# A change to a kernel

A Trainium2 kernel in raw Bass. Each change is traced through the code before it is run; then its result is given, and at the end why.

## The inputs

From the reference program:

~~~python
D_MODEL = 1024
BATCH = 1
SEQ = 512
DEPTH = 1
GRID_W = 64
HEAD_DIM = 64
RWKV_HEADS = 8
RWKV_WIDTH = RWKV_HEADS * HEAD_DIM
DECAY_RANK = 64
ICLR_RANK = 64
GATE_RANK = 128
NA_HEADS = 8
NA_WIDTH = NA_HEADS * HEAD_DIM
NA_MAX_WIN_ROWS = 8
NA_WIN_COLS = 16
N_GROUPS = 4
EXPERTS_PER_GROUP = 8
N_EXPERTS = N_GROUPS * EXPERTS_PER_GROUP
D_EXPERT = 256
TOP_K_IN_GROUP = 2
RMS_EPS = 1e-6
GN_EPS = 64e-5
NEG_INF = -1e30
RWKV_COLS = 3 * RWKV_WIDTH + 2 * DECAY_RANK + 2 * ICLR_RANK + GATE_RANK
NA_COLS = 3 * NA_WIDTH
GATE_COLS = 2 * D_MODEL
IN_COLS = RWKV_COLS + NA_COLS + GATE_COLS
RWKV_SPLITS = (RWKV_WIDTH, 2 * RWKV_WIDTH, 3 * RWKV_WIDTH,
               3 * RWKV_WIDTH + DECAY_RANK, 3 * RWKV_WIDTH + 2 * DECAY_RANK,
               3 * RWKV_WIDTH + 2 * DECAY_RANK + ICLR_RANK,
               3 * RWKV_WIDTH + 2 * DECAY_RANK + 2 * ICLR_RANK)
IN_SPLITS = (RWKV_COLS, RWKV_COLS + NA_WIDTH, RWKV_COLS + 2 * NA_WIDTH, RWKV_COLS + 3 * NA_WIDTH)
def setup_inputs(seed=0):
    out = dict(first_inputs(seed))
    for name, value in second_inputs(seed + 1).items():
        if name != "x":
            out[name + "_2"] = value
    return out
def setup_inputs(seed=0):
    import zlib
    import numpy as np
    out = dict(_drawn_inputs(seed))
    spreads = {}
    factors = {'lnx_b': 6.333,
     'q_gain': 6.386,
     'k_gain': 5.107,
     'rpb': 3.18,
     'b_gate': 8.0,
     'b_router_group': 21.745,
     'b_router_expert': 3.629,
     'hy_conv_b_2': 3.984,
     'hy_f_b1_2': 2.867,
     'hy_sin_freq_2': 4.491,
     'gla_b_a_2': 8.0,
     'gla_norm_g_2': 6.554,
     'gdn_norm_g_2': 4.825,
     'lnx_g': 2.834,
     'norm2_g_2': 3.01,
     'hy_f_b2_2': 4.564}
    for name, (base, spread) in spreads.items():
        noise = np.random.default_rng([zlib.crc32(name.encode()), seed]).standard_normal(out[name].shape)
        drawn = base * np.exp(spread * noise) if base else spread * noise
        out[name] = __import__('jax').numpy.asarray(drawn.astype(out[name].dtype))
    for name, factor in factors.items():
        out[name] = (out[name] * factor).astype(out[name].dtype)
    return out
~~~

## The kernel

This version passes the check below. Parts that the changes do not touch are left out, as marked.

~~~python
from contextlib import ExitStack
import numpy as np
import concourse.bass as bass
from concourse import mybir
F32 = mybir.dt.float32
U32 = mybir.dt.uint32
F32R = mybir.dt.float32r
ACT = mybir.ActivationFunctionType
ALU = mybir.AluOpType
AX = mybir.AxisListType
P = 128
D = 1024
DB = D // P
T = 512
NT = T // P
CTX = 256
T2 = CTX + T
NT2 = T2 // P
GRID_W = 64
RH, HD = 8, 64
RW = RH * HD
RB = RW // P
NE = 32
PAIRS, SLOTS = NE // 2, 64
RING = 6
UNIT = 1024
MOE_RING = 24
RMS_EPS, GN_EPS, L2_EPS = 1e-6, 64e-5, 1e-12
DECAY = float(np.exp(-0.5))
NO_ROW = 4095
MG = 6
HY_C = 256
NFREQ = 512
GLA_H, GLA_DK, GLA_DV = 4, 48, 96
GDN_H, GDN_D = 4, 96
VW = 384
def table(*items):
    at, out = 0, {}
# ... lines 39 to 42 left out
CONST, N_CONST = table(("ident", P), ("ones", P), ("ones64", P), ("attn_f", 2 * P), ("attn_b", 2 * P),
                       ("eye64", 64), ("lv64_f", 6 * 64), ("lv64_b", 6 * 64))
COL, N_COL = table(("norm1_g", 8), ("mu_prev", 15), ("mu_next", 15), ("a0_f", 4), ("a0_b", 4),
# ... lines 46 to 54 stand in the diff
STREAM, N_UNITS = table(("heads", 27), ("gate", 16), ("o", 8), ("out", 8),
                        ("moe", NE * 6), ("mix", 31),
# ... lines 57 to 59 left out
        self.sem, self.base, self.n = sem, 0, 0
    def up(self, by=1):
        self.n += by
        return by
    def at(self, n):
        assert self.base + n > 0
        return self.base + n
# ... lines 67 to 69 left out
class Core:
    def __init__(self, nc, dram, ctx):
        self.nc, self.dram, self.ctx = nc, dram, ctx
        self.signals, self.spare, self.names, self.place, self.made = {}, [], {}, {}, 0
        self.ring = self.sb("ring", [P, RING, UNIT])
        self.landed = [ctx.enter_context(nc.semaphore(f"unit_landed{s}")) for s in range(RING)]
# ... lines 76 to 78 left out
        self.cols = self.sb("cols", [P, N_COL])
        self.xT, self.A, self.B = (self.sb(n, [P, DB, T]) for n in ("xT", "wide_a", "wide_b"))
        self.silu_c = self.sb("silu_c", [P, DB, 2])
        self.mod = self.sb("mod", [P, 48, 2])
        self.gain = self.sb("gain", [P, 3, DB])
        self.ps = ctx.enter_context(nc.psum_tensor("ps", [P, 8, 512], F32))
    def sb(self, name, shape, ctx=None, dt=F32, side=None):
        self.names[name] = n = self.names.setdefault(name, 0) + 1
        x = (ctx or self.ctx).enter_context(self.nc.sbuf_tensor(f"{name}_{n}" if n > 1 else name, shape, dt, side=side))
# ... lines 88 to 96 stand in the diff
            self.made += 0 if old else 1
            self.signals[name] = self.spare.pop() if old else Signal(self.ctx.enter_context(self.nc.semaphore(f"{name}_{self.made}")))
        return self.signals[name]
# ... lines 100 to 102 left out
    def stage_end(self):
        for s in self.signals.values():
            s.base, s.n = s.base + s.n, 0
    def c(self, name):
        a, n = CONST[name]
        return self.const[:, a:a + n]
    def col(self, name, i=0, p0=0, p1=P):
        a, n = COL[name]
        return self.cols[p0:p1, a + i:a + i + 1]
    def stream(self, sp, units):
        end = min(self.taken_at_stage + units + RING, N_UNITS)
        while self.issued < end:
# ... lines 115 to 117 left out
            sp.dma_start(self.ring[:, u % RING, :], self.dram["stream"][u]).then_inc(self.landed[u % RING], 16)
# ... lines 119 to 129 left out
    def block(self):
        self.taken_at_stage = self.taken
        return self.nc.Block()
class Split:
    def __init__(self, k, st, n=2):
        self.k, self.n = k, n
        self.hi, self.lo = (k.sb("weights_" + x, [P, n, UNIT], st, F32R) for x in ("hi", "lo"))
# ... lines 137 to 140 left out
    def round(self, act, i):
        w, landed, full = self.unit(i)
        act.wait_ge(landed, full)
        if i >= self.n:
            act.wait_ge(self.done.sem, self.done.at(i - self.n + 1))
        act.copy(self.hi[:, i % self.n, :], w).then_inc(self.cast.sem, self.cast.up())
    def rest(self, eng, i):
        eng.wait_ge(self.cast.sem, self.cast.at(i + 1))
        eng.tensor_tensor(self.lo[:, i % self.n, :], self.unit(i)[0], self.hi[:, i % self.n, :], ALU.subtract).then_inc(self.k.used, 1)
# ... lines 150 to 160 left out
class Norm:
    def __init__(self, k, st, bank, n=T, name="rms", store=None):
        self.k, self.bank, self.tiles, self.n = k, bank, n // P, n
        self.sq, self.r = (k.sb(name + "_sq", [P, 3, n], st), k.sb(name + "_r", [P, P], st)) if store is None else store
        self.squared, self.added, self.summed, self.rooted, self.inverted, self.spread_done = (
            k.sig(f"{name}_{x}") for x in ("squared", "added", "summed", "rooted", "inverted", "spread"))
    def square(self, act, b, x):
        if b >= 3:
            act.wait_ge(self.added.sem, self.added.at(b - 2))
        act.activation(self.sq[:, 1 + b % 2 if b else 0, :], x, ACT.Square).then_inc(self.squared.sem, self.squared.up())
    def add(self, dve, b):
        dve.wait_ge(self.squared.sem, self.squared.at(b + 1))
        if b > 1:
            dve.wait_ge(self.added.sem, self.added.at(b - 1))
        dve.tensor_tensor(self.sq[:, 0, :], self.sq[:, 0, :], self.sq[:, 1 + b % 2, :], ALU.add).then_inc(self.added.sem, self.added.up())
    def sum(self, pe):
# ... lines 177 to 180 left out
        mm.then_inc(self.summed.sem, self.summed.up())
    def root(self, act, eps=RMS_EPS):
        rows = slice(0, 32 * self.tiles)
        act.wait_ge(self.summed.sem, self.summed.at(1))
        act.activation(self.r[rows, :], self.k.ps[rows, self.bank, 0:P], ACT.Sqrt, scale=1.0 / D, bias=eps).then_inc(
            self.rooted.sem, self.rooted.up())
# ... lines 187 to 190 left out
    def spread(self, pe):
        rows = 32 * self.tiles
# ... lines 193 to 211 left out
def stage_heads(k, h, rT, rkT, rvT, lora, yT, scaled_x, raw, sq, std, root):
    units = HEAD_UNITS
    with ExitStack() as st:
# ... lines 215 to 223 left out
        stat = k.sb("na_stat", [P, 3, 32], st)
        norm = Norm(k, st, 6, store=(lora, root))
        with k.block() as block:
            x_in, got = [k.sig(f"x_landed{i}") for i in range(4)], k.sig("load")
            h_scaled, h_rounded, h_rested = (k.sig(x) for x in ("h_scaled", "h_rounded", "h_rested"))
            kept, scaled, shifted = k.sig("kept"), k.sig("scaled"), k.sig("shifted")
            squared, summed, rooted, normed, chain = (k.sig(x) for x in ("squared", "summed", "rooted", "normed", "chain_v"))
# ... lines 231 to 233 left out
            t_ready, pt_copied, o_ready, y_copied = (k.sig(x) for x in ("t_ready", "pt_copied", "o_ready", "y_copied"))
# ... lines 235 to 353 left out
                def root(n):
                    act.wait_ge(summed.sem, summed.at(n + 1))
                    if n >= 2:
                        act.wait_ge(normed.sem, normed.at(n - 1))
                    f = 1.0 / HD if n % 2 else 1.0
                    act.activation(std[:, n % 2, :], k.ps[:, 6, :], ACT.Sqrt, scale=f, bias=f * HD * RMS_EPS).then_inc(rooted.sem, rooted.up())
# ... lines 360 to 509 left out
            def _(pool):
                pool.dma_start(mask[:, :], k.dram["na_mask"]).then_inc(rel_in.sem, rel_in.up(16))
                for p in range(4):
                    if p >= 2:
                        pool.wait_ge(biased.sem, biased.at(8 * (p - 1)))
                    pool.dma_start(rel[:, p % 2, :, :], k.dram["rel"][p]).then_inc(rel_in.sem, rel_in.up(16))
                    pool.wait_ge(rel_in.sem, rel_in.at(16 * (p + 2)))
                    v = rel[:, p % 2, :, :]
                    pool.tensor_tensor(v, v, mask[:, :].unsqueeze(1).broadcast_to([P, 2, NA_COLS]), ALU.add).then_inc(masked.sem, masked.up())
            @block.sync
            def _(sp):
                for i in range(4):
                    sp.dma_start(k.xT[:, 2 * i:2 * i + 2, :], k.dram["xT"][:, 2 * i:2 * i + 2, :]).then_inc(x_in[i].sem, x_in[i].up(16))
                sp.dma_start(k.const[:, :], k.dram["const"]).then_inc(got.sem, got.up(16))
                sp.dma_start(k.cols[:, :], k.dram["cols"]).then_inc(got.sem, got.up(16))
                k.stream(sp, len(units))
# ... lines 526 to 531 left out
        self.k, self.bank = k, bank
        self.XX = k.sb(name + "_XX", [P, 2, 8, 2, 64], st)
        self.M, self.Y = k.sb(name + "_M", [P, 8, 64], st), k.sb(name + "_Y", [P, 8, 64], st)
        self.masked, self.first, self.turned, self.y_ready, self.y_copied, self.z_ready, self.updated = (
            k.sig("inv_" + x) for x in ("masked", "first", "turned", "y_ready", "y_copied", "z_ready", "updated"))
# ... lines 537 to 601 left out
TASKS = [("f", 0), ("b", 3), ("f", 1), ("b", 2), ("f", 2), ("b", 1), ("f", 3), ("b", 0)]
def stage_core(k, row, up, hsum, lora, kT, rT, kkT, vt, bonus, y):
    N = len(TASKS)
# ... lines 605 to 992 left out
        sq = k.sb("kk_sq", [P, RB, T], s2)
# ... lines 994 to 1006 left out
                    sp.dma_start(row[:, i, :], k.dram["rows"][:, a:a + n].broadcast_to([P, n])).then_inc(got.sem, got.up(16))
                sp.wait_ge(got.sem, got.at(80))
            @block.scalar
            def _(act):
                act.activation(lora[:, 0, :], lora[:, 0, :], ACT.Tanh).then_inc(squashed.sem, squashed.up())
                act.activation(lora[:, 2, :], lora[:, 2, :], ACT.Sigmoid).then_inc(squashed.sem, squashed.up())
                for b in range(RB):
                    act.wait_ge(scaled.sem, scaled.at(b + 1))
                    act.activation(sq[:, b, :], kkT[:, b, :], ACT.Square).then_inc(squared.sem, squared.up())
                for b in range(RB):
                    act.wait_ge(summed.sem, summed.at(b + 1))
                    act.activation(sq[:, b, :], k.ps[:, b, :], ACT.Sqrt, bias=L2_EPS).then_inc(rooted.sem, rooted.up())
            @block.tensor
            def _(pe):
                for b in range(RB):
                    pe.wait_ge(squared.sem, squared.at(b + 1))
                    pe.matmul(k.ps[:, b, :], k.c("ones64"), sq[:, b, :], start=True, stop=True).then_inc(summed.sem, summed.up())
                for t in range(NT):
                    for b in range(RB):
                        mm = pe.transpose(k.ps[:, 4 + t, b * P:(b + 1) * P], vT[:, b, t * P:(t + 1) * P], k.c("ident"))
                    mm.then_inc(v_ready.sem, v_ready.up())
# ... lines 1028 to 1047 left out
    y, sq = yaT, kkT
# ... lines 1049 to 1054 left out
        stat = k.sb("gn_stat", [P, 2, NT * RH], st)
        w = Split(k, st, 3)
        wm, part = k.sb("w_mod", [P, 4, UNIT], st), k.sb("mod_part", [P, 2, UNIT], st)
# ... lines 1058 to 1179 left out
                        act.dma_start(br, k.dram["rows"][:, a:a + n_row].broadcast_to([P, n_row])).then_inc(wr_in.sem, wr_in.up(16))
# ... lines 1181 to 1296 left out
            def _(sp):
                a, n = MAT["g_up"]
                sp.dma_start(g_up, k.dram["mats"][:, a:a + n]).then_inc(got.sem, got.up(16))
                for i, name in enumerate(("lnx_g", "lnx_b")):
                    a, n = ROW[name]
                    sp.dma_start(row[:, i, :], k.dram["rows"][:, a:a + n].broadcast_to([P, n])).then_inc(got.sem, got.up(16))
                sp.dma_start(k.xT[:, :, :], k.dram["xT"]).then_inc(x_in.sem, x_in.up(16))
                k.stream(sp, 32)
        k.stage_end()
    return norm, (consts[:, 0:12], br, consts[:, 12:12 + MAT["slot_vals"][1]], consts[:, 12 + MAT["slot_vals"][1]:])
def mod_sums(k, pe, rows, bank=7):
    for m in range(DB * len(rows)):
        mm = pe.matmul(k.ps[:, bank, m:m + 1], rows[m // DB][:, m % DB * P:(m % DB + 1) * P], k.c("ones")[:, 0:1], start=True, stop=True)
    return mm
# ... lines 1311 to 1321 left out
        before = k.sb("hot_before", [P, NT + 1, NE], st)
# ... lines 1323 to 1465 left out
            def _(pool):
                pool.memset(rows[:, :, :], 0.0).then_inc(filled.sem, filled.up())
# ... lines 1468 to 1785 left out
        ready, done, chain = k.sig("y_ready"), k.sig("x_done"), k.sig("chain_v")
        @block.tensor
        def _(pe):
            for b in range(DB):
                for t in range(NT):
                    mm = pe.transpose(k.ps[:, b, t * P:(t + 1) * P], acc[:, t, b * P:(b + 1) * P], k.c("ident"))
                mm.then_inc(ready.sem, ready.up())
            norm.sum(pe)
            norm.spread(pe)
        @block.scalar
        def _(act):
            for b in range(DB):
                act.wait_ge(done.sem, done.at(b + 1))
                norm.square(act, b, k.xT[:, b, :])
            norm.root(act)
# ... lines 1801 to 1816 left out
MIX_UNITS = [("misc", 0), ("k", 0), ("hy", 0), ("k", 1), ("hy", 1), ("k", 2), ("hy", 2), ("k", 3), ("hy", 3),
# ... lines 1818 to 1830 left out
def stage_mixer_in(k, h, hc, u_hy, gq, gk, gv, g_gate, dq, dk, dv, d_gate, aT, gt, la, ldec, beta, room, gain, shift):
    units, N = MIX_UNITS, len(MIX_UNITS)
    flat = k.xT[:, :, :].rearrange("p b t -> p (b t)")
    tv, tc = (flat[:, 2 * T2 * i:2 * T2 * (i + 1)].rearrange("p (i t) -> p i t", t=T2) for i in range(2))
    sq = flat[:, 4 * T2:5 * T2]
    sp1 = g_gate.rearrange("p b t -> p (b t)").rearrange("p (c n) -> p c n", n=256)
    with ExitStack() as st:
        w = Split(k, st)
        a2 = k.sb("gla_a2", [P, 256], st)
        row = k.sb("gate_rows", [P, 512 + 16], st)
        root, picks = d_gate[:, 2, :], d_gate[:, 1, 0:64]
        pre = d_gate[:, 1, 64:64 + 24 * NT2].rearrange("p (i c n) -> p i c n", i=3, n=8)
        scaled_x = room[:, 0:DB * T].rearrange("p (b t) -> p b t", t=T)
        with k.block() as block:
# ... lines 1845 to 1976 left out
                            act.wait_ge(side_ready.sem, side_ready.at(turned("gv", b - 2)))
# ... lines 1978 to 2037 left out
                    act.activation(dst, src, ACT.Copy if kind == "gv" else ACT.Silu).then_inc(side_a.sem, side_a.up())
# ... lines 2039 to 2065 left out
            def _(dve):
                def leave(i):
# ... lines 2068 to 2070 left out
                    if kind in CONV:
# ... lines 2072 to 2074 left out
                        for n, (dst, src, seg) in enumerate(parts):
                            d = dst.rearrange("p (s x) -> p s x", s=seg)
                            s = src.rearrange("p (s x) -> p s x", s=seg)
                            L = s.shape[2]
# ... lines 2079 to 2094 left out
                            dve.wait_ge(side_ready.sem, side_ready.at(turned("gv", b - 2)))
# ... lines 2096 to 2180 left out
            def _(pool):
                pool.memset(root[:, :], 1.0).then_inc(blank_r.sem, blank_r.up())
                pool.memset(picks[:, :], 0.0).then_inc(blank_r.sem, blank_r.up())
                pool.wait_ge(blank_r.sem, blank_r.at(2))
                pool.memset(picks[:, 31:32], 1.0).then_inc(blank_r.sem, blank_r.up())
# ... lines 2186 to 2190 left out
                sp.dma_start(row[:, 0:512], k.dram["rows"][:, a:a + n].broadcast_to([P, n])).then_inc(got.sem, got.up(16))
                a, n = ROW["a_log"][0], 16
                sp.dma_start(row[:, 512:528], k.dram["rows"][:, a:a + n].broadcast_to([P, n])).then_inc(got.sem, got.up(16))
                sp.dma_start(k.dram["x_mid"], k.xT[:, :, :]).then_inc(saved.sem, saved.up(16))
# ... lines 2195 to 2213 left out
        wm, total = [wide[:, i, :] for i in range(3)], wide[:, 3, :]
        orders = [(u[:, 2:4, :], u[:, 0:2, :]), (u[:, 4:6, :], yT)]
        src = u[:, 0:2, :]
# ... lines 2217 to 2240 left out
                    sp.dma_start(wm[n % 3], k.dram["w_mod"][3 * DB + n]).then_inc(mod_in[n % 3].sem, mod_in[n % 3].up(16))
# ... lines 2242 to 2398 left out
                    dve.tensor_tensor(k.mod[:, a:a + DB, 0], k.ps[:, 0 if i else 2, 0:DB], k.cols[:, COL["b_mod"][0] + a:COL["b_mod"][0] + a + DB],
                                      ALU.add).then_inc(m_added.sem, m_added.up())
# ... lines 2401 to 2429 left out
        def _(pe):
            for i, (dst, src, *at) in enumerate(jobs):
                if i >= 8:
                    pe.wait_ge(done[i % 2].sem, done[i % 2].at((i - 8) // 2 + 1))
                n, p0 = src.shape[0], at[0] if at else 0
                pe.transpose(k.ps[:, i % 8, 0:n], src, k.c("ident")[p0:p0 + n, p0:p0 + n]).then_inc(ready.sem, ready.up())
        @block.scalar
        def _(act):
            for i in range(0, len(jobs), 2):
                act.wait_ge(ready.sem, ready.at(i + 1))
                dst = jobs[i][0]
                act.copy(dst, k.ps[:, i % 8, 0:dst.shape[1]]).then_inc(done[0].sem, done[0].up())
        @block.vector
        def _(dve):
            for i in range(1, len(jobs), 2):
                dve.wait_ge(ready.sem, ready.at(i + 1))
                dst = jobs[i][0]
                dve.tensor_copy(dst, k.ps[:, i % 8, 0:dst.shape[1]]).then_inc(done[1].sem, done[1].up())
    k.stage_end()
CHUNKS = [(("f", n), ("b", (1, 0, 5, 4, 3, 2)[n])) for n in range(NT2)]
def stage_recur(k, gla, gdn, scores_at, states_at, y_gla, y_gdn):
    gq, gk, gv, la = gla
    dq, dk, dkt, dv, ldec, beta = gdn
    N, V, D6 = NT2, GLA_DV, GDN_D
    with ExitStack() as st:
        LT, AT = scores_at[:, 0:4, :].rearrange("p a (h t) -> p a h t", t=P), scores_at[:, 4:8, :].rearrange("p a (h t) -> p a h t", t=P)
        dec, decs = (k.B[:, 2 * i:2 * i + 2, :].rearrange("p i (h t) -> p i h t", t=P) for i in range(2))
        gs, eg = k.sb("gdn_g", [P, 2, NT2, 4], st), k.sb("gdn_eg", [P, 2, 2, NT2, 4], st)
# ... lines 2458 to 2465 left out
        with k.block() as block:
# ... lines 2467 to 2703 left out
            def _(dve):
# ... lines 2705 to 2748 left out
                def gla_keep_output(n):
# ... lines 2750 to 2752 left out
                    for i, (d, c) in enumerate(CHUNKS[n]):
                        out = y_gla[:, c - 2, :].rearrange("p (b e v) -> p e b v", e=2, v=V)
                        got = k.ps[:, 4:6, 2 * i * V:(2 * i + 2) * V].rearrange("p e (b v) -> p e b v", v=V)
# ... lines 2756 to 2828 left out
                def keep_state(n):
                    dve.wait_ge(m_ready.sem, m_ready.at(n + 1))
# ... lines 2831 to 2834 left out
                def keep_output(n):
                    dve.wait_ge(y_ready.sem, y_ready.at(n - 1))
                    dve.wait_ge(o_done.sem, o_done.at(n - 1))
                    if n >= 4:
# ... lines 2839 to 2842 left out
                        dve.wait_ge(y_done.sem, y_done.at(n - 2))
# ... lines 2844 to 2846 left out
                    ins.then_inc(y_done.sem, y_done.up())
# ... lines 2848 to 2897 left out
            def _(pool):
                def lt(n, g):
                    return LT[:, 2 * (n % 2) + g, :, :]
                for t in range(N + 1):
# ... lines 2902 to 2913 left out
                    if C:
                        for g in range(2):
# ... lines 2916 to 2969 stand in the diff
    with ExitStack() as st:
# ... lines 2971 to 2979 stand in the diff
            s_rounded, s_rested, h_scaled, h_rounded, h_rested = (
                k.sig(x) for x in ("src_rounded", "src_rested", "h_scaled", "h_rounded", "h_rested"))
            relu_done, h_done, x_done, rounded, rested = (k.sig(x) for x in ("relu_done", "he_done", "x_done", "rounded", "rested"))
# ... lines 2983 to 3000 stand in the diff
                norm.sum(pe)
                norm.spread(pe)
                for half in range(2):
                    for i in range(HB):
                        u = unit(half, i)
                        w.ready(pe, u)
                        if u == DB + 6:
                            pe.wait_ge(mod_done.sem, mod_done.at(DB))
                            mod_sums(k, pe, [wm[:, 0, :]]).then_inc(m_ready.sem, m_ready.up())
                        if u == DB + 7:
                            pe.wait_ge(m_added.sem, m_added.at(1))
                        if i >= 8:
                            pe.wait_ge(relu_done.sem, relu_done.at(half * HB + i - 7))
                        elif half:
# ... lines 3015 to 3021 left out
                    for i in range(DB):
                        pe.wait_ge(relu_done.sem, relu_done.at(half * HB + 9 + i))
                        for j in range(2):
                            u = unit(half, HB + 2 * i + j)
                            w.ready(pe, u)
                            for kt in range(8):
# ... lines 3028 to 3030 left out
                                mm = product(pe, k.ps[:, i, :], w.parts(u, kt * P, (kt + 1) * P), (hi[:, f, :], lo[:, f, :]), f == 0, f == HB - 1)
                            mm.then_inc(w.done.sem, w.done.up())
                last.sum(pe)
# ... lines 3034 to 3045 stand in the diff
                norm.square(act, DB - 1, k.xT[:, DB - 1, :])
                norm.root(act)
                w.round(act, DB + 1)
                for b in range(DB):
                    act.wait_ge(h_scaled.sem, h_scaled.at(b + 1))
                    act.activation(h[0][:, b, :], scaled_x[:, b % 4, :], ACT.Identity, bias=shift(b)).then_inc(h_rounded.sem, h_rounded.up())
                for half in range(2):
                    for i in range(HB):
                        if half or i:
# ... lines 3055 to 3064 stand in the diff
                        act.wait_ge(h_done.sem, h_done.at(n + 1))
                        act.copy(hi[:, i, :], hid[:, n % 2, :]).then_inc(rounded.sem, rounded.up())
                    for i in range(U2):
                        if unit(half, HB + i) + 1 < N:
# ... lines 3069 to 3077 left out
            def _(pool):
                for n in range(2 * HB):
                    pool.wait_ge(relu_done.sem, relu_done.at(n + 1))
                    if n >= 2:
                        pool.wait_ge(rested.sem, rested.at(n - 1))
                    pool.tensor_tensor(hid[:, n % 2, :], relu[:, n % 2, :], relu[:, n % 2, :], ALU.mult).then_inc(h_done.sem, h_done.up())
            @block.vector
            def _(dve):
                def scale_x(b):
                    if b >= 4:
                        dve.wait_ge(h_rested.sem, h_rested.at(b - 3))
                    dve.scalar_tensor_tensor(scaled_x[:, b % 4, :], k.xT[:, b, :], gain(b), norm.factors, ALU.mult, ALU.mult).then_inc(
# ... lines 3090 to 3105 stand in the diff
                    dve.scalar_tensor_tensor(k.xT[:, i, :], k.ps[:, i, :], out_factor(i), k.xT[:, i, :], ALU.mult, ALU.add).then_inc(x_done.sem, x_done.up())
                    if i > 1:
                        norm.add(dve, i - 1)
                norm.add(dve, DB - 1)
                norm.invert(dve)
                w.rest(dve, DB + 1)
                dve.wait_ge(norm.spread_done.sem, norm.spread_done.at(1))
                scale_x(0)
                for b in range(DB):
                    if b + 1 < DB:
                        scale_x(b + 1)
                    dve.wait_ge(h_rounded.sem, h_rounded.at(b + 1))
                    dve.scalar_tensor_tensor(h[1][:, b, :], scaled_x[:, b % 4, :], shift(b), h[0][:, b, :],
                                             ALU.add, ALU.subtract).then_inc(h_rested.sem, h_rested.up())
                for half in range(2):
                    for i in range(HB):
                        if half or i:
                            w.rest(dve, unit(half, i) + 1)
                        n = half * HB + i
# ... lines 3125 to 3131 stand in the diff
                            dve.wait_ge(m_ready.sem, m_ready.at(1))
                            dve.tensor_tensor(k.mod[:, 40:48, 0], k.ps[:, 7, 0:8], k.cols[:, a:a + 8], ALU.add).then_inc(m_added.sem, m_added.up())
                    for i in range(U2):
                        if unit(half, HB + i) + 1 < N:
                            w.rest(dve, unit(half, HB + i) + 1)
                        if i % 2:
                            b = i // 2
                            w.wait(dve, unit(half, HB + i))
                            dve.wait_ge(x_done.sem, x_done.at(DB * (half + 1) + b))
                            dve.scalar_tensor_tensor(k.xT[:, b, :], k.ps[:, b, :], mlp_factor(b), k.xT[:, b, :], ALU.mult, ALU.add).then_inc(x_done.sem, x_done.up())
# ... lines 3142 to 3146 left out
                for b in range(DB):
                    dve.scalar_tensor_tensor(k.xT[:, b, :], k.xT[:, b, :], k.col("final_g", b), last.factors, ALU.mult, ALU.mult).then_inc(
# ... lines 3149 to 3155 stand in the diff
                    sp.wait_ge(y_done.sem, y_done.at(b + 1))
                    sp.dma_start(k.dram["out"][:, b, :], k.xT[:, b, :]).then_inc(stored.sem, stored.up(16))
                sp.wait_ge(stored.sem, stored.at(16 * DB))
        k.stage_end()
def program(nc, dram):
    dram["slots"], dram["h_tok"], dram["picks"], dram["x_mid"], dram["mod_acc"] = (
        nc.dram_tensor(n, shape, F32).ap() for n, shape in (("slots", (P * PAIRS, 1)), ("h_tok", (T, D)), ("picks", (2 * T, D)),
                                                            ("x_mid", (P, DB, T)),
                                                            ("mod_acc", (P, len(MOD_ROWS), UNIT))))
    with ExitStack() as ctx:
        k = Core(nc, dram, ctx)
        late = ctx.enter_context(ExitStack())
        with ExitStack() as b1:
            h = [k.rounded(x) for x in (k.A, k.B)]
            lora, up = k.sb("lora", [P, 3, T], b1), k.sb("w_up", [P, 2, RW], b1)
            row = k.sb("rw_rows", [P, 2, RW], b1)
# ... lines 3172 to 3184 left out
            def right(name, shape, dt=F32):
                return k.sb(name, shape, late, dt, side="right")
            wt, e8, g4 = right("pick_weight", [P, 2, NT]), right("router_e8", [P, 5, NT, 8]), right("router_g4", [P, 3, NT, 4])
            slot_row, slot_tok = (right(n, [P, PAIRS], U32) for n in ("slot_row", "slot_tok"))
            count, rows = right("count", [P, 1], U32), right("sp_rows", [P, 2, D])
# ... lines 3190 to 3197 left out
        with ExitStack() as b1:
# ... lines 3199 to 3201 left out
            stage_moe(k, k.A, acc, slot_row, slot_tok, count, wt, rows, e8, g4, slots, slots_in, spare, hc)
            stage_add_tokens(k, acc, Norm(k, b1, 6, name="seq"))
        late.close()
        k.retire()
# ... lines 3206 to 3219 stand in the diff
                dq, dk, dv = part(qkv, 0, 4 * T, "h", T), part(qkv, 4 * T, 4 * T2, "h", T2), part(qkv, 4 * T + 4 * T2, NT2 * VW, "t", VW)
                u = mixT[:, 2:8, :]
                with ExitStack() as proj:
                    h = [k.sb("hm_" + x, [P, DB, T], proj, F32R) for x in ("hi", "lo")]
                    las = la[:, :].rearrange("p (d t n) -> p d t n", d=2, n=256)
                    stage_mixer_in(k, h, hc, u, gq, gk, gv, g_gate, dq, dk, dv, d_gate, aT, gt, las, ldec, beta, qkv,
                                   lambda b: gain[:, 0, b:b + 1], lambda b: mod[:, b, 0:1])
                stage_hyena(k, u, mixT, flat)
                with ExitStack() as rec:
# ... lines 3229 to 3241 stand in the diff
    kk, n = w.shape
    return w.reshape(kk // P, P, n // P, P).transpose(2, 1, 0, 3).reshape(n // P, P, kk)
# ... lines 3244 to 3255 left out
def _colmajor(v):
    return v.reshape(-1, P).T
def host_constants():
# ... lines 3259 to 3277 left out
    rows = (np.arange(2)[:, None] * T + np.arange(NT)[None] * P).reshape(1, -1) + i[:, None]
# ... lines 3279 to 3294 left out
    back = win.copy()
    back[0] = 0
# ... lines 3297 to 3302 left out
def host_layout(a):
# ... lines 3304 to 3329 left out
    for n, (at, units) in STREAM.items():
# ... lines 3331 to 3340 left out
    col = {
        **{n: _colmajor(l[n]) for n in ("norm1_g", "mu_prev", "mu_next", "a0_f", "a0_b", "k_k", "k_a", "b_gate",
                                        "norm2_g", "norm1_g_2", "norm2_g_2")},
        "r_k": _colmajor(l["r_k"].reshape(-1)), "b_mod": _colmajor(l["b_mod_2"]),
        "q_gain": np.concatenate([l["q_gain"]] * 2)[:, None], "k_gain": np.concatenate([l["k_gain"]] * 2)[:, None],
        "cc": np.stack([_colmajor(l["c_2"][0]), _colmajor(l["c_ctx_2"])], 2).reshape(P, 16),
# ... lines 3347 to 3352 stand in the diff
    row = {
# ... lines 3354 to 3360 stand in the diff
    a2 = np.zeros((P, 256), f)
    a2[0:16], a2[32:48] = (_slots(l["gla_w_a2_2"][d], 4, 48, 64) for d in range(2))
# ... lines 3363 to 3373 left out
    w_mod = l["w_mod_2"].reshape(DB, P, MG, UNIT).transpose(2, 0, 1, 3).reshape(MG * DB, P, UNIT)
# ... lines 3375 to 3382 left out
    arrays, dram = {}, {}
# ... lines 3384 to 3386 left out
        dram[name] = nc.dram_tensor(name + "_in", a.shape, F32, kind="ExternalInput").ap()
# ... lines 3388 to 3392 left out
~~~

## The check

Each version is built for the chip and then run in the instruction-level simulator with its race detector on. The run must end, and the outputs must be finite and agree with the reference within bounds. A version can fail by a data race, a semaphore race, a deadlock, NaN or inf, wrong values, a read of memory that it has not written, or a refusal by the build. The simulator fills memory that was never written with NaN and refuses most reads of bytes that still belong to an earlier tile.

## Change 1, to the kernel above

~~~diff
--- before.py
+++ after.py
@@ -46,9 +46,9 @@
                    ("k_k", 4), ("k_a", 4), ("r_k", 4), ("b_gate", 16), ("norm2_g", 8),
                    ("q_gain", 1), ("k_gain", 1), ("norm1_g_2", 8), ("norm2_g_2", 8), ("b_mod", 48),
                    ("cc", 16), ("hy_w", 18), ("hy_b", 6), ("hy_d", 4), ("gdn_w", 77),
-                   ("final_g", 8), ("hy_b1", 1), ("hy_b2", 1), ("hy_f1", 1), ("hy_f2", 1))
+                   ("final_g", 8), ("hy_b1", 1), ("hy_b2", 1), ("hy_f1", 1), ("hy_f2", 1), ("gla_g", 3), ("gdn_g", 3))
 ROW, N_ROW = table(("w0_f", RW), ("w0_b", RW), ("lnx_g", RW), ("lnx_b", RW), ("b_router", 36),
-                   ("gla_b", 512), ("gla_g", 96), ("gdn_g", 96), ("a_log", 8), ("dt_bias", 8))
+                   ("gla_b", 512), ("a_log", 8), ("dt_bias", 8))
 MAT, N_MAT = table(("w_up", RW), ("a_up", RW), ("g_up", RW), ("hsum", RB * 8), ("router", DB * 36),
                    ("hy_w1", 64), ("hy_w2", 64), ("hy_w3", 1024), ("gla_a2", 256),
                    ("gidx", 12), ("slot_vals", 2 * NT + NE), ("iota", P))
@@ -88,9 +88,9 @@
         if side is None:
             self.place[x.name] = self.nc.sbuf_base - 4 * int(np.prod(shape[1:]))
         return x
-    def rounded(self, x, shape=None):
+    def rounded(self, x, shape=None, dt=F32R):
         self.names[x.name] = n = self.names.setdefault(x.name, 0) + 1
-        return self.nc.alloc_sbuf_tensor_at(f"{x.name}_round{n}", shape or x.shape, F32R, offset=self.place[x.name])
+        return self.nc.alloc_sbuf_tensor_at(f"{x.name}_round{n}", shape or x.shape, dt, offset=self.place[x.name])
     def sig(self, name):
         if name not in self.signals:
             old = self.spare and not name.startswith(("own_", "dense_"))
@@ -2916,54 +2916,8 @@
                             pool.wait_ge(lt_done.sem, lt_done.at(2 * t + g + 1))
                             inv.mask(pool, t, 0, g, lt(t, g), g == 1)
         k.stage_end()
-def stage_head_norm(k, y, name, gateT, yT, b0, reload=False):
-    HV = 96
-    N = NT * 4
-    with ExitStack() as st:
-        sq = k.sb("hn_sq", [P, NT, VW], st)
-        stat = k.sb("hn_stat", [P, N], st)
-        row = k.sb("hn_row", [P, HV], st)
-        with k.block() as block:
-            got, chain, v_done, rooted, y_done, y_ready, y_copied = (
-                k.sig(x) for x in ("load", "chain_v", "var_done", "rooted", "y_done", "y_ready", "y_copied"))
-            back = k.sig("x_landed")
-            @block.sync
-            def _(sp):
-                a, n = ROW[name]
-                sp.dma_start(row[:, :], k.dram["rows"][:, a:a + n].broadcast_to([P, n])).then_inc(got.sem, got.up(16))
-                if reload:
-                    sp.dma_start(k.xT[:, :, :], k.dram["x_mid"]).then_inc(back.sem, back.up(16))
-                    sp.wait_ge(back.sem, back.at(16))
-            @block.tensor
-            def _(pe):
-                pe.wait_ge(y_done.sem, y_done.at(1))
-                for b in range(3):
-                    for t in range(NT):
-                        mm = pe.transpose(k.ps[:, b, t * P:(t + 1) * P], y[:, t, b * P:(b + 1) * P], k.c("ident"))
-                    mm.then_inc(y_ready.sem, y_ready.up())
-            @block.scalar
-            def _(act):
-                act.wait_ge(v_done.sem, v_done.at(1))
-                act.activation(stat[:, :], stat[:, :], ACT.Sqrt, scale=1.0 / HV, bias=RMS_EPS).then_inc(rooted.sem, rooted.up())
-            @block.vector
-            def _(dve):
-                yh = y[:, :, :].rearrange("p t (h c) -> p (t h) c", c=HV)
-                sh = sq[:, :, :].rearrange("p t (h c) -> p (t h) c", c=HV)
-                dve.tensor_tensor(sh, yh, yh, ALU.mult).then_inc(chain.sem, chain.up())
-                dve.wait_ge(chain.sem, chain.last)
-                dve.tensor_reduce(stat[:, :], sh, AX.X, ALU.add).then_inc(v_done.sem, v_done.up())
-                dve.wait_ge(rooted.sem, rooted.at(1))
-                dve.reciprocal(stat[:, :], stat[:, :]).then_inc(chain.sem, chain.up())
-                dve.wait_ge(chain.sem, chain.last)
-                dve.tensor_tensor(yh, yh, stat[:, :].unsqueeze(2).broadcast_to([P, N, HV]), ALU.mult).then_inc(chain.sem, chain.up())
-                dve.wait_ge(chain.sem, chain.last)
-                dve.wait_ge(got.sem, got.at(16))
-                dve.tensor_tensor(yh, yh, row[:, :].unsqueeze(1).broadcast_to([P, N, HV]), ALU.mult).then_inc(y_done.sem, y_done.up())
-                for b in range(3):
-                    dve.wait_ge(y_ready.sem, y_ready.at(b + 1))
-                    dve.tensor_tensor(yT[:, b0 + b, :], k.ps[:, b, :], gateT[:, b, :], ALU.mult).then_inc(y_copied.sem, y_copied.up())
-        k.stage_end()
-def stage_tail(k, src, out_factor, gain, shift, mlp_factor):
+def stage_tail(k, src, heads, out_factor, gain, shift, mlp_factor):
+    HV, N_HEAD = 96, NT * 4
     HB = 16
     U2 = 2 * DB
     N = DB + 2 * (HB + U2)
@@ -2971,9 +2925,13 @@
         w = Split(k, st)
         h = [k.rounded(x) for x in (k.B, k.A)]
         hi, lo = (k.sb("mlp_" + x, [P, HB, T], st, F32R) for x in ("hi", "lo"))
-        relu, hid = k.sb("mlp_relu", [P, 2, T], st), k.sb("mlp_hid", [P, 2, T], st)
         scaled_x = k.sb("h_scaled", [P, 4, T], st)
-        wm = k.sb("w_mod", [P, 6, UNIT], st)
+        relu, hid = scaled_x[:, 0:2, :], scaled_x[:, 2:4, :]
+        wm = k.sb("w_mod", [P, 3, UNIT], st)
+        stat = k.sb("hn_stat", [P, 2, N_HEAD], st)
+        early = k.rounded(hi, dt=F32)
+        head_sq = [early[:, 8 + 3 * i:11 + 3 * i, :].rearrange("p b t -> p (b t)").rearrange("p (n c) -> p n c", c=HV) for i in range(2)]
+        by_head = [y[:, :, :].rearrange("p t (h c) -> p (t h) c", c=HV) for y, _, _ in heads]
         norm = Norm(k, st, 7)
         last = Norm(k, st, 7, name="final", store=(norm.sq, norm.r))
         with k.block() as block:
@@ -2983,18 +2941,32 @@
             y_done, stored = k.sig("y_done"), k.sig("stored")
             def unit(half, i):
                 return DB + half * (HB + U2) + i
-            mod_in, mod_done, m_ready, m_added = [k.sig(f"mod_landed{i}") for i in range(6)], k.sig("mod_summed"), k.sig("mod_ready"), k.sig("mod_added")
+            mod_in, mod_done, m_ready, m_added = [k.sig(f"mod_landed{i}") for i in range(3)], k.sig("mod_summed"), k.sig("mod_ready"), k.sig("mod_added")
+            hn_squared, hn_summed, hn_rooted, hn_inverted, hn_scaled, hn_turned, hn_gated, back = (
+                k.sig("hn_" + x) for x in ("squared", "summed", "rooted", "inverted", "scaled", "turned", "gated", "landed"))
             def mod_tile(n):
-                return n if n < 6 else n - 5
+                return n if n < 3 else 1 + (n - 1) % 2
+            def head_block(b):
+                return divmod(b - 2, 3)
             def load_mod(eng, n):
                 i = mod_tile(n)
                 eng.dma_start(wm[:, i, :], k.dram["w_mod"][5 * DB + n]).then_inc(mod_in[i].sem, mod_in[i].up(16))
             @block.tensor
             def _(pe):
+                def turn_heads(i):
+                    pe.wait_ge(hn_scaled.sem, hn_scaled.at(i + 1))
+                    for b in range(3):
+                        for t in range(NT):
+                            mm = pe.transpose(k.ps[:, 1 + 3 * i + b, t * P:(t + 1) * P], heads[i][0][:, t, b * P:(b + 1) * P], k.c("ident"))
+                        mm.then_inc(hn_turned.sem, hn_turned.up())
                 for i in range(DB):
                     w.ready(pe, i)
+                    if 1 <= i < 7:
+                        pe.wait_ge(hn_gated.sem, hn_gated.at(i))
                     for kt in range(DB):
                         if i == 0:
+                            if kt in (2, 5):
+                                turn_heads(kt // 5)
                             pe.wait_ge(s_rested.sem, s_rested.at(kt + 1))
                         mm = product(pe, k.ps[:, i, :], w.parts(i, kt * P, (kt + 1) * P), (hi[:, kt, :], lo[:, kt, :]), kt == 0, kt == DB - 1)
                     mm.then_inc(w.done.sem, w.done.up())
@@ -3034,12 +3006,23 @@
                 last.spread(pe)
             @block.scalar
             def _(act):
+                def root(i):
+                    act.wait_ge(hn_summed.sem, hn_summed.at(i + 1))
+                    act.activation(stat[:, i, :], stat[:, i, :], ACT.Sqrt, scale=1.0 / HV, bias=RMS_EPS).then_inc(hn_rooted.sem, hn_rooted.up())
+                for i in range(2):
+                    act.activation(head_sq[i], by_head[i], ACT.Square).then_inc(hn_squared.sem, hn_squared.up())
                 w.round(act, 0)
-                for kt in range(DB):
+                for kt in range(2):
+                    act.copy(hi[:, kt, :], src[:, kt, :]).then_inc(s_rounded.sem, s_rounded.up())
+                root(0)
+                root(1)
+                w.round(act, 1)
+                for kt in range(2, DB):
+                    act.wait_ge(hn_gated.sem, hn_gated.at(kt - 1))
                     act.copy(hi[:, kt, :], src[:, kt, :]).then_inc(s_rounded.sem, s_rounded.up())
                 for i in range(DB):
-                    w.round(act, i + 1)
                     if i:
+                        w.round(act, i + 1)
                         act.wait_ge(x_done.sem, x_done.at(i))
                         norm.square(act, i - 1, k.xT[:, i - 1, :])
                 act.wait_ge(x_done.sem, x_done.at(DB))
@@ -3055,10 +3038,10 @@
                             w.round(act, unit(half, i) + 1)
                         n = half * HB + i
                         w.wait(act, unit(half, i))
-                        if n == 3:
-                            act.wait_ge(mod_done.sem, mod_done.at(3))
-                            load_mod(act, 6)
-                            load_mod(act, 7)
+                        if n < 5:
+                            for i_mod in ((3,), (4,), (5,), (6,), (7,))[n]:
+                                act.wait_ge(mod_done.sem, mod_done.at(i_mod - 1))
+                                load_mod(act, i_mod)
                         if n >= 2:
                             act.wait_ge(h_done.sem, h_done.at(n - 1))
                         act.activation(relu[:, n % 2, :], k.ps[:, i % 8, :], ACT.Relu).then_inc(relu_done.sem, relu_done.up())
@@ -3090,16 +3073,43 @@
                         h_scaled.sem, h_scaled.up())
                 def mod_sum(n):
                     i, c = mod_tile(n), k.silu_c[:, n, 0:1]
-                    dve.wait_ge(mod_in[i].sem, mod_in[i].at(16 * (1 + n // 6)))
+                    dve.wait_ge(mod_in[i].sem, mod_in[i].at(16 * (1 + max(0, (n - 1) // 2))))
                     if n == 0:
                         dve.tensor_scalar(wm[:, 0, :], wm[:, 0, :], c, None, ALU.mult).then_inc(mod_done.sem, mod_done.up())
                     else:
                         dve.wait_ge(mod_done.sem, mod_done.at(n))
                         dve.scalar_tensor_tensor(wm[:, 0, :], wm[:, i, :], c, wm[:, 0, :], ALU.mult, ALU.add).then_inc(mod_done.sem, mod_done.up())
-                w.rest(dve, 0)
-                for kt in range(DB):
+                def rest_src(kt):
                     dve.wait_ge(s_rounded.sem, s_rounded.at(kt + 1))
                     dve.tensor_tensor(lo[:, kt, :], src[:, kt, :], hi[:, kt, :], ALU.subtract).then_inc(s_rested.sem, s_rested.up())
+                def scale_heads(i):
+                    dve.wait_ge(hn_rooted.sem, hn_rooted.at(i + 1))
+                    dve.reciprocal(stat[:, i, :], stat[:, i, :]).then_inc(hn_inverted.sem, hn_inverted.up())
+                    dve.wait_ge(hn_inverted.sem, hn_inverted.at(i + 1))
+                    dve.tensor_tensor(by_head[i], by_head[i], stat[:, i, :].unsqueeze(2).broadcast_to([P, N_HEAD, HV]), ALU.mult).then_inc(
+                        hn_scaled.sem, hn_scaled.up())
+                def gate_heads(b):
+                    i, j = head_block(b)
+                    dve.wait_ge(hn_scaled.sem, hn_scaled.at(2))
+                    dve.wait_ge(hn_turned.sem, hn_turned.at(b - 1 if i == 0 else 6))
+                    dve.scalar_tensor_tensor(src[:, b, :], k.ps[:, b - 1, :], k.col(heads[i][2], j), heads[i][1][:, j, :], ALU.mult, ALU.mult).then_inc(
+                        hn_gated.sem, hn_gated.up())
+                for i in range(2):
+                    dve.wait_ge(hn_squared.sem, hn_squared.at(i + 1))
+                    dve.tensor_reduce(stat[:, i, :], head_sq[i], AX.X, ALU.add).then_inc(hn_summed.sem, hn_summed.up())
+                w.rest(dve, 0)
+                scale_heads(0)
+                rest_src(0)
+                rest_src(1)
+                scale_heads(1)
+                for b in range(2, 5):
+                    gate_heads(b)
+                for b in range(2, 5):
+                    rest_src(b)
+                    gate_heads(b + 3)
+                for b in range(5, DB):
+                    rest_src(b)
+                dve.wait_ge(back.sem, back.at(16))
                 for i in range(DB):
                     w.rest(dve, i + 1)
                     w.wait(dve, i)
@@ -3125,7 +3135,7 @@
                         dve.wait_ge(rounded.sem, rounded.at(n + 1))
                         dve.tensor_tensor(lo[:, i, :], hid[:, n % 2, :], hi[:, i, :], ALU.subtract).then_inc(rested.sem, rested.up())
                         if n < 5:
-                            for m in ((0,), (1, 2), (3,), (4, 5), (6, 7))[n]:
+                            for m in ((0, 1), (2, 3), (4, 5), (6,), (7,))[n]:
                                 mod_sum(m)
                         if n == 5:
                             a = COL["b_mod"][0] + 5 * DB
@@ -3149,7 +3159,8 @@
                         y_done.sem, y_done.up())
             @block.sync
             def _(sp):
-                for n in range(6):
+                sp.dma_start(k.xT[:, :, :], k.dram["x_mid"]).then_inc(back.sem, back.up(16))
+                for n in range(3):
                     load_mod(sp, n)
                 k.stream(sp, N)
                 for b in range(DB):
@@ -3206,14 +3217,14 @@
         with ExitStack() as b2:
             mod, gain = k.mod, k.gain
             mixT = k.A
+            g_gate, d_gate = (k.sb(n, [P, 3, T], b2, side="right") for n in ("gla_gate", "gdn_gate"))
             with ExitStack() as mixer:
                 ldec, beta = k.sb("ldec", [P, NT2, 8], mixer), k.sb("beta", [P, NT2, 8], mixer)
                 aT, gt = k.sb("aT2", [P, T2], mixer), k.sb("gt", [P, NT2, 16], mixer)
                 la = k.sb("gla_la", [P, 2 * NT2 * 256], mixer)
                 gq, gk = k.sb("gla_q", [P, 2, T], mixer), k.sb("gla_k", [P, 2, T2], mixer)
-                gv, g_gate = k.sb("gla_v", [P, NT2, VW], mixer), k.sb("gla_gate", [P, 3, T], mixer)
+                gv = k.sb("gla_v", [P, NT2, VW], mixer)
                 qkv = k.sb("gdn_qkv", [P, 4 * T + 4 * T2 + NT2 * VW], mixer)
-                d_gate = k.sb("gdn_gate", [P, 3, T], mixer)
                 def part(x, at, n, a, inner):
                     return x[:, at:at + n].rearrange("p (%s n) -> p %s n" % (a, a), n=inner)
                 flat = k.xT[:, :, :].rearrange("p b t -> p (b t)")
@@ -3229,13 +3240,11 @@
                     dkt = k.sb("gdn_kt", [P, NT2, GDN_H, GDN_D], rec)
                     stage_to_tokens(k, [(dkt[:, t, h, :], dk[0:GDN_D, h, t * P:(t + 1) * P])
                                         for t in range(NT2) for h in range(GDN_H)])
-                    y_gdn = k.sb("gdn_y", [P, NT, VW], rec)
+                    y_gdn = k.sb("gdn_y", [P, NT, VW], b2, side="right")
                     y_gla = mixT[:, 5:8, :].rearrange("p b t -> p (b t)").rearrange("p (t v) -> p t v", v=VW)
                     stage_recur(k, (gq, gk, gv, las), (dq, dk, dkt, dv, ldec, beta), k.xT, aT, y_gla, y_gdn)
-                    stage_head_norm(k, y_gla, "gla_g", g_gate, mixT, 2)
-                    stage_head_norm(k, y_gdn, "gdn_g", d_gate, mixT, 5, reload=True)
             k.retire()
-            stage_tail(k, mixT, lambda i: mod[:, 16 + i, 0:1], lambda b: gain[:, 2, b:b + 1], lambda b: mod[:, 24 + b, 0:1],
+            stage_tail(k, mixT, ((y_gla, g_gate, "gla_g"), (y_gdn, d_gate, "gdn_g")), lambda i: mod[:, 16 + i, 0:1], lambda b: gain[:, 2, b:b + 1], lambda b: mod[:, 24 + b, 0:1],
                        lambda i: mod[:, 40 + i, 0:1])
         assert k.taken == k.issued == N_UNITS
 def _blocks(w, cols=P):
@@ -3347,6 +3356,7 @@
         "hy_w": l["hy_conv_w_2"].reshape(3, 6, P).transpose(2, 1, 0).reshape(P, 18),
         "hy_b": _colmajor(l["hy_conv_b_2"]), "hy_d": _colmajor(l["hy_d_2"].reshape(-1)),
         "gdn_w": gdn_w.reshape(P, 77), "final_g": _colmajor(l["final_norm_g_2"]),
+        "gla_g": _colmajor(np.tile(l["gla_norm_g_2"], 4)), "gdn_g": _colmajor(np.tile(l["gdn_norm_g_2"], 4)),
         "hy_b1": pad(l["hy_f_b1_2"][:, None]), "hy_b2": pad(l["hy_f_b2_2"][:, None]),
         "hy_f1": pad(l["hy_sin_freq_2"][0][:, None]), "hy_f2": pad(l["hy_sin_freq_2"][1][:, None]),
     }
@@ -3354,7 +3364,7 @@
         "w0_f": l["w0_f"], "w0_b": l["w0_b"], "lnx_g": l["lnx_g"], "lnx_b": l["lnx_b"],
         "b_router": np.concatenate([l["b_router_group"], l["b_router_expert"]]),
         "gla_b": np.concatenate([_slots(l["gla_b_a_2"][d][None], 4, 48, 64)[0] for d in range(2)]),
-        "gla_g": l["gla_norm_g_2"], "gdn_g": l["gdn_norm_g_2"], "a_log": l["gdn_a_log_2"].reshape(-1),
+        "a_log": l["gdn_a_log_2"].reshape(-1),
         "dt_bias": l["gdn_dt_bias_2"].reshape(-1),
     }
     router = np.hstack([l["w_router_group"], l["w_router_expert"]]).reshape(DB, P, 36).transpose(1, 0, 2)
~~~

### Trace

1. The hunks, in order.
   - `COL` gains `gla_g` and `gdn_g`, 3 columns each; `ROW` loses them.
   - `rounded` takes a dtype.
   - `stage_head_norm` is removed, and `stage_tail` takes `heads`.
   - The tail's buffers change. `relu` and `hid` become slots 0:2 and 2:4 of `scaled_x`. `wm` drops from 6 tiles to 3. `stat` is new. `early` is an F32 alias of `hi`, with `head_sq` in its blocks 8 to 13.
   - New `hn_*` semaphores, plus `mod_tile`, `head_block` and `load_mod` over 3 tiles.
   - PE gets `turn_heads` (banks 1 to 3 and 4 to 6) inside unit 0, and waits on `hn_gated` for units 1 to 6.
   - ACT gets the squares, the roots and gated copies, and a new modulation load schedule.
   - DVE gets `scale_heads`, `gate_heads`, `rest_src` and a new order of `mod_sum`.
   - SP reloads `xT` from `x_mid` and loads 3 tiles.
   - The gates and `y_gdn` move to the right side under `b2`; host arrays follow.

2. Constants. `np.tile(gla_norm_g_2, 4)` gives 384 values, and `_colmajor` makes that [128, 3], matching 3 columns. After the transpose, channel b*128+p sits on partition p, so `k.col(heads[i][2], j)` is the right per-partition gain. This closes.

3. Space in the tail.
   - `relu` and `hid` gave up 8 KiB and `wm` gave up 12 KiB.
   - The two gates and `y_gdn` now stay live: 3 × 6144 bytes = 18 KiB. `stat` adds 128 bytes.
   - The net is 20480 − 18432 − 128 = 1920 bytes less than before, so the tail does not outgrow its old size.

4. Aliases.
   - `head_sq` is written by ACT and read by DVE's `tensor_reduce`. ACT's `root(0)` and `root(1)` wait on `hn_summed` at 1 and 2, before ACT writes `hi[:, 8, :]` in the MLP. The rounded source uses only blocks 0 to 7. No overlap is found.
   - `relu` slot 0 is written after `w.wait(act, unit(0, 0))`. The PE waits on the rested `h` are among the left-out lines, but that product needs all of `h`, so nothing printed shows an early overwrite.
   - `y_gla` occupies `mixT[:, 5:8, :]`, which `gate_heads(5)` overwrites. It waits for `hn_turned` at 6, so all reads of `y_gla` are over. That protects the bytes; step 6 tests whether the wait can be met.

5. The start of the tail by hand.
   - ACT squares both heads, rounds unit 0, copies blocks 0 and 1 (`s_rounded` 2), then runs `root(0)` and `root(1)`.
   - DVE reduces both heads, runs `w.rest(dve, 0)`, `scale_heads(0)` (`hn_scaled` 1), `rest_src(0)` and `rest_src(1)` (`s_rested` 2), then `scale_heads(1)` (`hn_scaled` 2).
   - PE in unit 0 passes kt=0 and kt=1 on `s_rested` 1 and 2. At kt=2, `if kt in (2, 5): turn_heads(kt // 5)` runs `turn_heads(0)`, raising `hn_turned` to 3. It then waits for `s_rested.at(3)`.
   - Bank 0 stays open for the accumulation while the transposes write banks 1 to 3. Per the Trainium skill's page on PSUM, a `first_mm` clear covers only its own 2 KiB bank, so the sum is not disturbed.

6. DVE continues with `gate_heads(2)`, `(3)` and `(4)`. Here i=0, so the waits are `hn_turned` 1, 2 and 3, all reached. `hn_gated` becomes 3. Next comes the loop `for b in range(2, 5): rest_src(b); gate_heads(b + 3)`.
   - Trip b=2: ACT copies block 2 after `hn_gated.at(1)`, and `rest_src(2)` raises `s_rested` to 3. PE does kt=2.
   - `gate_heads(5)`: `head_block(5)` is `divmod(3, 3)` = (1, 0), so i=1 and the wait is `hn_turned.at(6)`. The value is 3.
   - Who raises it to 6? Only `turn_heads(1)`, called by PE at kt=5, because 5//5 = 1.
   - PE now stands at kt=3, at `pe.wait_ge(s_rested.sem, s_rested.at(kt + 1))`, which is 4.
   - Who raises `s_rested` to 4? Only `rest_src(3)`, the first call of trip b=3, behind `gate_heads(5)` on DVE's queue.
   - DVE waits for PE at kt=5, and PE at kt=3 waits for DVE. Could PE get past by another increment? `s_rested` is raised only in `rest_src`, once per call, and `hn_turned` only in `turn_heads`. Neither semaphore has another source in the printed code. The cycle holds on every schedule.

7. Modulation schedule. Tiles: n = 1, 3, 5, 7 use slot 1, and 2, 4, 6 use slot 2. The waits 16, 32, 48, 64 and 16, 32, 48 match the loads. A reload of tile n waits for `mod_done.at(n - 1)`, which covers the sum of n−2, the slot's previous user. The overwrite guard is right.

8. Can that guard be met?
   - ACT at n=0 waits for `mod_done.at(2)` before writing `relu` 0. The sums (0, 1) run on DVE at n=0, after `dve.wait_ge(rounded.sem, rounded.at(n + 1))`, that is, `rounded` 1.
   - That increment is ACT's own `act.copy(hi[:, 0, :], ...)` after `relu` 0. So ACT at n=0 waits for DVE, which waits for ACT's later copy.
   - This is a second cycle, later in the stage. The previous version asked for `mod_done` 3 only at n=3, when sums 0 to 2 came from n=0 and n=1.

9. Remaining places.
   - PE units 1 to 6 wait for `hn_gated.at(i)`; gate b=i+1 reads bank i, so unit i reuses its bank only after the read.
   - The `x_mid` reload is awaited by DVE through `back.at(16)` before `xT` is updated.
   - `gate_heads` has one PSUM tensor input and SBUF others, which the Trainium skill's PSUM page permits for VectorE.
   - `stat` passes reduce, root and reciprocal under semaphore waits. No race is seen ahead of the stall.

10. Weighing. Two cycles are certain. The first met is in unit 0 of the tail: DVE at `gate_heads(5)` waiting for `hn_turned` 6, and PE at kt=3 waiting for `s_rested` 4. The second, around `mod_done` 2, would be met after it. Nothing printed before them shows a race, a bad read or a refused operand. The forecast is that the kernel stops in a deadlock.

Verdict before the run: it deadlocks (chance of passing: 2 in 100).

### Result

The version deadlocked.

~~~text
DeadlockException: Deadlock detected!
simulate(): machine quiescent with 47 timeline(s) still parked — deadlock:
  core 0 I-16701: parked on SemWait { wait: SyncWait { sync_type: semaphore, id: 122, ant_name: Some("h_rested_16"), wait_mode: sem_ge_imm, wait_value: Some(14), wait_reg: None }, receive_overhead_ns: 29 }
  core 0 I-1
~~~

## Trying a fix

Steps 6 and 8 found both cycles: `hn_turned` 6 against `s_rested` 4, then `mod_done` 2 against `rounded` 1. The cut message shows a wait for 14 on `h_rested_16`; semaphores are reused and renamed, so neither owner nor base is known. The loads at n=1 to 4 slip likewise.

~~~diff
--- before.py
+++ after.py
@@ -2966,6 +2966,6 @@
                     for kt in range(DB):
                         if i == 0:
-                            if kt in (2, 5):
-                                turn_heads(kt // 5)
+                            if kt in (2, 3):
+                                turn_heads(kt - 2)
                             pe.wait_ge(s_rested.sem, s_rested.at(kt + 1))
                         mm = product(pe, k.ps[:, i, :], w.parts(i, kt * P, (kt + 1) * P), (hi[:, kt, :], lo[:, kt, :]), kt == 0, kt == DB - 1)
@@ -3040,5 +3040,5 @@
                         w.wait(act, unit(half, i))
                         if n < 5:
-                            for i_mod in ((3,), (4,), (5,), (6,), (7,))[n]:
+                            for i_mod in ((), (3,), (4, 5), (6, 7), ())[n]:
                                 act.wait_ge(mod_done.sem, mod_done.at(i_mod - 1))
                                 load_mod(act, i_mod)
~~~

At kt=3 PE runs `turn_heads(1)` before waiting for `s_rested` 4; it needs only `hn_scaled` 2, raised before the gates. ACT then asks for `mod_done` up to 2, 4 and 6 at n=1, 2 and 3, all from earlier DVE trips, and issues each load before its sum. Slot counts stay 16 to 64. The remaining risk is a race or wrong value hidden behind the stalls, chiefly where `relu` and `hid` share `scaled_x` and a wait on `h` is not printed. Chance of passing: 86 in 100.

The patched version passed the check.

The run confirms that both cycles are gone in the simulator; the patched version was not run on a chip. No run tested either hunk alone. "The loads at n=1 to 4 slip likewise" is true of n=1 only and false of n=2 to 4: n=1 asks for `mod_done` 3 with 2 sums done, a wait that could not be met either, but `mod_done.at(i_mod - 1)` at n=2 to 4 asks for 4, 5 and 6, already supplied by DVE's n=1 and n=2. The patch cures. It gives up the products at kt=3 and 4 ahead of `turn_heads(1)`; delaying `gate_heads(5)` was another place.

## Why change 1 failed

The rule comes from the code: a wait never ends when the increment that it needs depends, through the other queues, on work queued behind that wait, and this decides both cycles. Before the change, `stage_head_norm` finished in a block of its own, so no gate stood between the tail's `rest_src` steps, and the reloads asked only for sums of earlier trips. The kernel would hang on a chip too: these waits cannot be met, and the Trainium skill's hang-debugging page names unsatisfiable semaphore waits as a cause.

The trace in hindsight. Step 6 decided it, and it holds.

Step 8's second cycle also holds in the printed code, but the failing run does not show it, being stopped earlier. The patched version removes both together, so the pass does not show what either cycle would have done alone.

Step 4's clearance of `relu` rested partly on left-out PE waits. The patched version keeps the `relu`, `hid` and gate placements and passed, so the check found no fault in them.

To carry over. When work is interleaved into loops that run on several engines, write their queues side by side and check for each wait that its increment does not depend, directly or through another queue, on the waiter's own later work.
